# A change to a kernel

A Trainium2 kernel in raw Bass. Each change is traced through the code before it is run; then its result is given, and at the end why.

## The inputs

From the reference program:

~~~python
D_MODEL = 1024
BATCH = 1
SEQ = 512
DEPTH = 1
HEAD_DIM = 64
FOX_HEADS = 8
NSA_HEADS = 8
NSA_KV_GROUPS = 2
NSA_REP = NSA_HEADS // NSA_KV_GROUPS
CMP_BLOCK = 32
CMP_STRIDE = 16
CMP_HIDDEN = 256
SLC_BLOCK = 64
SLC_TOPK = 16
WINDOW = 512
Q_BLOCK = 128
REL_BUCKETS = 32
REL_MAX_DIST = 128
D_FF = 4 * D_MODEL
RMS_EPS = 1e-6
NEG_INF = -1e30
FORCED_SCORE = 1e4
SCALE = HEAD_DIM ** -0.5
FOX_W = FOX_HEADS * HEAD_DIM
NSA_W = NSA_HEADS * HEAD_DIM
KV_W = NSA_KV_GROUPS * HEAD_DIM
IN_SPLITS = (FOX_W, FOX_W, FOX_W, FOX_HEADS,
             NSA_W, KV_W, KV_W, KV_W, KV_W, KV_W, KV_W, 3 * NSA_HEADS,
             D_MODEL, D_MODEL)
IN_WIDTH = sum(IN_SPLITS)
GRID_W = 64
CTX_LEN = 256
N_HEADS = 8
N_KV_HEADS = 2
HEAD_DIM_2 = 128
ROPE_THETA = 10000.0
CONV_DIM = 512
CONV_WIDTH = 31
FFN_DIM = 2816
FFN_CONV_WIDTH = 3
EPS = 1e-6
Q_DIM = N_HEADS * HEAD_DIM_2
KV_DIM = N_KV_HEADS * HEAD_DIM_2
IN_DIM = Q_DIM + 2 * KV_DIM + 2 * CONV_DIM + 2 * D_MODEL
def setup_inputs(seed=0):
    out = dict(first_inputs(seed))
    for name, value in second_inputs(seed + 1).items():
        if name != "x":
            out[name + "_2"] = value
    return out
def setup_inputs(seed=0):
    import zlib
    import numpy as np
    out = dict(_drawn_inputs(seed))
    spreads = {}
    factors = {'g_attn': 3.253,
     'cmp_pe_k': 6.225,
     'ctx_2': 8.0,
     'c_ctx_2': 3.549,
     'b_mod_2': 2.823,
     'norm1_g_2': 8.0,
     'q_norm_g_2': 8.0,
     'k_norm_g_2': 8.0,
     'conv_dw_b_2': 22.118,
     'conv_ln_g_2': 34.257,
     'conv_ln_b_2': 33.24,
     'norm2_g_2': 8.0,
     'ffn_dw_b_2': 23.131,
     'final_g_2': 9.161}
    for name, (base, spread) in spreads.items():
        noise = np.random.default_rng([zlib.crc32(name.encode()), seed]).standard_normal(out[name].shape)
        drawn = base * np.exp(spread * noise) if base else spread * noise
        out[name] = __import__('jax').numpy.asarray(drawn.astype(out[name].dtype))
    for name, factor in factors.items():
        out[name] = (out[name] * factor).astype(out[name].dtype)
    return out
~~~

## The kernel

This version passes the check below. Parts that the changes do not touch are left out, as marked.

~~~python
from contextlib import ExitStack
import numpy as np
import concourse.bass as bass
from concourse import mybir
F32 = mybir.dt.float32
F32R = mybir.dt.float32r
ALU = mybir.AluOpType
ACT = mybir.ActivationFunctionType
AX = mybir.AxisListType.X
P = 128
T = 512
D = 1024
KT = D // P
NT = T // P
FOX_PAIRS = 4
# ... lines 16 to 19 left out
CW = 32
FF = 4 * D
CTX = 256
H2, KV2 = 8, 2
# ... lines 24 to 33 left out
RING = 4
AHEAD = 2
REL_W = 639
C_ID, C_ONE, C_ROW, C_EPS, C_MASK, C_FOLD, C_COS, C_SIN = 0, 128, 256, 257, 264, 392, 456, 968
# ... lines 38 to 50 left out
GROUPS += [("kv2", 4), ("glu", 8), ("q2", 8), ("gate2", 16), ("attn_out", 8), ("conv_out", 4), ("out2", 8)]
HID = [8, 8, 6]
for _c in range(3):
    GROUPS += [(f"up_{_c}", 2 * HID[_c]), (f"down_{_c}", 8)]
PROJ = ["kc", "vc", "q0", "q1", "q2", "q3", "k0", "k1", "k2", "k3", "low", "c0", "v0", "v1", "c1", "v2", "v3", "c2",
# ... lines 56 to 66 left out
BASE, PANELS = {}, 0
for _n, _w in GROUPS:
    BASE[_n] = PANELS
    PANELS += _w
COUNT = dict(GROUPS)
def build(nc, a, out):
# ... lines 73 to 76 left out
    def place(name, shape, dt, at=None):
        n = int(np.prod(shape[1:]))
        n = (n + 7) // 8 * 8
        if at is None:
            at = mark["at"]
            mark["at"] += n
        assert at + n <= room, (name, at, n, room)
        return nc.alloc_sbuf_tensor_at(name, list(shape), dt, offset=base0 + 4 * at)
    raw = place("raw", [P, RING, 8, P], F32)
    w_hi = place("w_hi", [P, RING, 8, P], F32R)
    w_lo = place("w_lo", [P, RING, 8, P], F32R, 0)
# ... lines 88 to 90 left out
    X = place("X", [P, KT, T], F32)
# ... lines 92 to 96 left out
    sq_acc = place("sq_acc", [P, T], F32)
# ... lines 98 to 116 left out
    cmp_at = pool + 16896
    pt_hi = place("pt_hi", [P, 1280], F32R, cmp_at)
    pt_lo = place("pt_lo", [P, 1280], F32R, cmp_at + 1280)
    bias = place("bias", [P, 2, T], F32, spare)
    hsum = place("hsum", [P, 2, 256], F32, spare + 1024)
    sb = [place(f"sb{n}", [P, 1280], F32, at)
          for n, at in enumerate((rstd_at, rstd_at + 1280, cmp_at + 3584))]
    nqs = place("nqs", [P, 8, T], F32R, x_at)
    HALF = [slice(0, 64), slice(64, 128)]
    CMP_ROWS = [slice(0, CW), slice(CW, 2 * CW)]
    o_hi_of = [t[:].rearrange("p (k h) n -> p k h n", h=2)[:, :, 0, :] for t in (qs, nqs)]
    o_lo_of = [t[:].rearrange("p (k h) n -> p k h n", h=2)[:, :, 1, :] for t in (qs, nqs)]
    kd = [place(f"kd{n}", [P, 2, T], F32R, at) for n, at in enumerate((cst_at + C_COS, cmp_at + 2560))]
    blk_f = place("blk_f", [P, 16, 64], F32, cmp_at)
    blk = [place(f"blk{j}", [P, 16, 2, 64], F32R, cmp_at + 1024 + 2048 * j) for j in range(2)]
# ... lines 132 to 136 left out
    nq_v = place("nq_v", [P, T], F32, cmp_at)
    w2k = place("w2k", [P, 2, P], F32, tmp_at + 1024)
    w2v = place("w2v", [P, 2, 64], F32, tmp_at + 1280)
    lf_a = place("lf_a", [8, T], F32, rstd_at)
# ... lines 141 to 143 left out
    r_mask = place("r_mask", [8, 640], F32, spare + 2816)
    rs1 = place("rs1", [P, T], F32, tmp_at + 1536)
    sm = {"at": small_at}
    def sml(name, shape, dt=F32):
        t = place(name, shape, dt, sm["at"])
# ... lines 149 to 155 stand in the diff
            return vs[:, :, 2 * j:2 * j + 2, part, :]
        return vns[:, j - 4, :, :, part, :]
    kc_hi = sml("kc_hi", [P, 2, CW], F32R)
    kc_lo = sml("kc_lo", [P, 2, CW], F32R)
    gate_t = sml("gate_t", [P, NT, 24])
    row_max = sml("row_max", [P, 3, 4])
    neg_max = sml("neg_max", [P, 3, 4])
# ... lines 163 to 165 left out
    p_cmp = [sml("p_cmp0", [P, NT, CW]), sml("p_cmp1", [P, NT, CW]), place("p_cmp2", [P, NT, CW], F32, cmp_at + 5376)]
    hid_c = place("hid_c", [P, 2, 64], F32, cmp_at + 5504)
# ... lines 168 to 186 left out
    q2_hi = place("q2_hi", [P, H2, T], F32R, pool)
    q2_lo = place("q2_lo", [P, H2, T], F32R, pool + 4096)
# ... lines 189 to 208 left out
    q_r = place("q_r", [P, H2, NT], F32, spare + 3600)
# ... lines 210 to 230 left out
    ps = nc.alloc_psum_tensor("ps", [P, 8, T], F32)
    scratch_c = nc.dram_tensor("scratch_c", (8, T), F32).ap()
    scratch_x = nc.dram_tensor("scratch_x", (P, KT, T), F32).ap()
    scratch_f = nc.dram_tensor("scratch_f", (H2, P, NT), F32).ap()
# ... lines 235 to 238 left out
    def sem(name):
        if name not in sems:
            sems[name] = nc.alloc_semaphore(name)
        return sems[name]
    landed = [sem(f"panel_landed_{s}") for s in range(RING)]
    hi_ready = sem("panel_hi_ready")
    lo_ready = sem("panel_lo_ready")
    used = sem("panel_used")
    bank_free = sem("bank_free")
# ... lines 248 to 257 left out
    chain_v, chain_s = sem("vector_step"), sem("scalar_step")
# ... lines 259 to 304 left out
        bank, at = ((1, 3 * P), (2, 0), (1, 0), (0, 0))[t]
# ... lines 306 to 343 left out
    UNITS, PAIRS = 2 * H2, KEYS2 // (2 * P)
    CONV_BANK = (2, 0, 2, 6)
    def s2(e):
        return ps[:, 0:3, :].rearrange("p b n -> p (b n)")[:, KEYS2 * e:KEYS2 * (e + 1)]
# ... lines 348 to 412 left out
    def _(gp):
# ... lines 414 to 516 left out
        for m in range(8):
            gp.wait_ge(bank_free, BASE["attn_out"] + m + 1 + 2)
            gp.dma_start(X[:, m, :], scratch_x[:, m, :]).then_inc(sem("x_moved"), 16)
    @block.scalar
    def _(act):
        step = {"n": 0}
        def split_hi(i, u, group):
# ... lines 524 to 526 left out
            act.activation(w_hi[:, slot], raw[:, slot], ACT.Copy).then_inc(hi_ready, 1)
        def chain(ins):
            ins.then_inc(chain_s, 1)
            step["n"] += 1
            act.wait_ge(chain_s, step["n"])
# ... lines 532 to 576 left out
        def panel_hi(n, b=KT):
            act.wait_ge(landed[n % RING], 16 * (n // RING + 1))
            act.wait_ge(used, n + 1)
            act.activation(w_hi[:, n % RING, 0:b, :], raw[:, n % RING, 0:b, :], ACT.Copy).then_inc(hi_ready, 1)
# ... lines 581 to 587 left out
        def first_hi(m):
            act.wait_ge(landed[m], 16)
            act.activation(w_hi[:, m], raw[:, m], ACT.Copy).then_inc(hi_ready, 1)
# ... lines 591 to 597 left out
        for f in range(KT):
            act.wait_ge(in_x[X_PART_OF[f]], 16 if f else 32)
            act.activation(h_hi[:, f, :], X[:, f, :], ACT.Copy, scale=vcol("g_attn", f)).then_inc(n_hi, 1)
            if f in (0, 2):
                act.wait_ge(sem(f"first_slices_{f}"), 16)
                act.activation(w_hi[:, 0:2, f:f + 2, :], raw[:, 0:2, f:f + 2, :], ACT.Copy).then_inc(sem("first_high"), 1)
            if f == 4:
                for n in range(2):
                    act.wait_ge(landed[n], 16)
                    act.activation(w_hi[:, n, 4:8, :], raw[:, n, 4:8, :], ACT.Copy).then_inc(sem("first_high"), 1)
# ... lines 608 to 656 left out
        def hi_turn(s, j):
# ... lines 658 to 664 left out
            act.activation(pt_hi[0:rows, at:at + w], ps[0:rows, 4 + r % 2, 0:w], ACT.Copy).then_inc(sem("pt_hi_done"), 1)
# ... lines 666 to 680 left out
        for n, name in enumerate(PROJ[2:], 2):
# ... lines 682 to 699 left out
            if name == "c0":
                act.wait_ge(sem("forget_z"), 1)
                chain(act.activation(lf_a[:], zf[:], ACT.Abs))
                chain(act.activation(lf_a[:], lf_a[:], ACT.Exp, scale=-1.0))
                act.activation(lf_a[:], lf_a[:], ACT.Ln, bias=cst[0:8, C_ONE:C_ONE + 1]).then_inc(sem("low_columns"), 1)
# ... lines 705 to 928 left out
        def q2_hi_part(m):
            act.wait_ge(sem("q_val"), 2 * m + 2)
            act.activation(q2_hi[:, m, :], tmp_v[:, m % 2, :], ACT.Copy).then_inc(sem("q_hi_done"), 1)
        panel_hi(BASE["q2"] + AHEAD)
        for m in range(H2):
            q2_out(m)
            if m + 1 < H2:
# ... lines 936 to 938 left out
        act.wait_ge(sem("q_aux"), H2)
        act.activation(q_r[:], ps[:, 7, 0:H2 * NT].rearrange("p (h t) -> p h t", t=NT), ACT.Sqrt, bias=eps128)\
# ... lines 941 to 948 left out
        def gate2_sigmoid(g):
            act.wait_ge(bank_free, BASE["gate2"] + g + 1 + 2)
            act.activation(z2[g], z2[g], ACT.Sigmoid).then_inc(sem("gate_sig"), 1)
        def exp2(w, e):
            if w >= UNITS:
# ... lines 954 to 960 stand in the diff
                           accum_out=row_sum[:, h % 2, t:t + 1]).then_inc(sem("exp2_done"), 1)
        def hi_turn2(w, j):
            if 0 <= w < UNITS:
                r = PAIRS * w + j
                act.wait_ge(sem("turned2"), r + 1)
# ... lines 966 to 968 left out
        def o2_hi(h):
            act.wait_ge(sem("o_normed"), h + 1)
            act.activation(q2_hi[:, h, :], o_n[:], ACT.Copy).then_inc(sem("o2_hi_done"), 1)
        for w in range(UNITS + 2):
# ... lines 973 to 976 left out
            if w == UNITS:
                gate2_sigmoid(0)
            if w >= UNITS - 2:
# ... lines 980 to 987 left out
            if w == UNITS:
# ... lines 989 to 992 left out
        for m in range(8):
            i, u = divmod(m, RING)
            split_hi(i, u, "attn_out")
# ... lines 996 to 1002 left out
            if m == 3:
                act.wait_ge(sem("ln_column"), 2)
                act.activation(rstd[:], ps[:, 4, :], ACT.Sqrt, scale=1.0 / (CONV_T * P), bias=eps).then_inc(sem("ln_rms"), 1)
            if m in (4, 5):
                for f in (2 * m - 8, 2 * m - 7):
                    act.wait_ge(sem("ln_scaled"), f + 1)
                    act.wait_ge(sem("yc_lo_done"), f - 1) if f > 1 else None
                    chain(act.activation(tmp_s[:, f % 2, :], tmp_v[:, f % 2, :], ACT.Silu, scale=vcol("ln_g", f),
# ... lines 1011 to 1085 left out
    def _(dve):
        step = {"n": 0}
        def chain(ins):
            ins.then_inc(chain_v, 1)
            step["n"] += 1
            dve.wait_ge(chain_v, step["n"])
        def split_lo(i, u, group):
            slot = (u + AHEAD) % RING
            dve.wait_ge(hi_ready, i * RING + (BASE[group] + u + AHEAD + 1))
            dve.tensor_tensor(w_lo[:, slot], raw[:, slot], w_hi[:, slot].bitcast(F32), ALU.subtract).then_inc(lo_ready, 1)
        def low_panel():
            n, low = AT["low"], slice(32, 64)
            dve.wait_ge(hi_ready, n + 1)
            dve.tensor_tensor(w_hi[:, n % RING, :, low], raw[:, n % RING, :, low], w_hi[:, n % RING, :, low].bitcast(F32),
                              ALU.subtract).then_inc(lo_ready, 1)
# ... lines 1101 to 1107 left out
        def panel_lo(n, also=0, b=KT):
            dve.wait_ge(hi_ready, n + 1)
            dve.tensor_tensor(w_lo[:, n % RING, 0:b, :], raw[:, n % RING, 0:b, :], w_hi[:, n % RING, 0:b, :].bitcast(F32),
                              ALU.subtract)\
               .then_inc(lo_ready, 1 + also)
        dve.sem_inc(used, RING)
# ... lines 1114 to 1119 stand in the diff
            dve.wait_ge(n_hi, f + 1)
            dve.scalar_tensor_tensor(h_lo[:, f, :], X[:, f, :], vcol("g_attn", f), h_hi[:, f, :].bitcast(F32),
                                     ALU.mult, ALU.subtract).then_inc(n_lo, 1)
            if f in (0, 2):
                two = (slice(0, P), slice(0, 2), slice(f, f + 2))
                dve.wait_ge(sem("first_high"), f // 2 + 1)
                dve.tensor_tensor(w_lo[two], raw[two], w_hi[two].bitcast(F32), ALU.subtract).then_inc(sem("first_low"), 1)
            if f == 4:
                for n in range(2):
                    dve.wait_ge(sem("first_high"), n + 3)
                    dve.tensor_tensor(w_lo[:, n, 4:8, :], raw[:, n, 4:8, :], w_hi[:, n, 4:8, :].bitcast(F32), ALU.subtract)\
                       .then_inc(sem("first_low"), 1)
        dve.sem_inc(lo_ready, 2)
        for f in range(KT):
            dve.wait_ge(n_sq, f + 1)
            if f == 0:
                dve.tensor_copy(sq_acc[:], tmp_v[:, 0, :]).then_inc(n_acc, 1)
            else:
                dve.wait_ge(n_acc, f)
                dve.tensor_tensor(sq_acc[:], sq_acc[:], tmp_v[:, f % 2, :], ALU.add).then_inc(n_acc, 1)
# ... lines 1140 to 1144 left out
        chain(dve.reciprocal(rs1[:], rs1[:]))
        def blk_raw(kv, part):
# ... lines 1147 to 1154 left out
            dst = blk_f[64 * par:64 * par + 64, :, CW * g:CW * g + NCB]
            dve.tensor_tensor(dst, src, rms, ALU.mult).then_inc(sem("blk_raw"), 1)
        def blk_place(kv):
            pe = vec[:, V_AT["pe_v" if kv else "pe_k"]:V_AT["pe_v" if kv else "pe_k"] + 16]
            dve.wait_ge(sem("blk_raw"), 4 * kv + 4)
            for g in range(2):
                dst = blk_f[:, :, CW * g:CW * g + NCB]
# ... lines 1162 to 1192 left out
        for n, name in enumerate(PROJ[2:NONE], 2):
# ... lines 1194 to 1199 left out
            if name == "s0":
                dve.wait_ge(sem("rows_turned"), 1)
                chain(dve.tensor_copy(gate_t[:], ps[:, 7, 0:P].rearrange("p (t h) -> p t h", h=32)[:, :, 8:32]))
                dve.tensor_scalar(gate_t[:, 0, 0:24:3], gate_t[:, 0, 0:24:3], cst[:, C_ROW:C_ROW + 1], None, ALU.mult)\
                   .then_inc(sem("gate_t_ready"), 1)
            if name == "low":
                dve.wait_ge(used, done(n))
                dve.tensor_tensor(low_v[:], ps[0:32, BANK[name], :], rs1[0:32, :], ALU.mult)
                chain(dve.tensor_tensor(low_l[:], ps[32:64, BANK[name], :], rs1[32:64, :], ALU.mult))
                dve.tensor_tensor(low_v[:], low_v[:], low_l[:], ALU.add).then_inc(sem("proj_val"), 1)
                dve.wait_ge(sem("proj_val"), ORDER["low"] + 1)
                dve.tensor_scalar(zf[:], low_v[0:8, :], bf[:, 0:1], None, ALU.add).then_inc(sem("forget_z"), 1)
# ... lines 1212 to 1214 left out
                BETWEEN[name]()
            if name in SPLITS and name != "n3":
                proj_low(name)
            if name == "v1":
                dve.wait_ge(sem("forget_z"), 1)
# ... lines 1220 to 1226 stand in the diff
            if name == "q2":
                dve.wait_ge(in_small, 64)
                dve.wait_ge(sem("rel_out"), 1)
                dve.scalar_tensor_tensor(r8[:, 0:T], ps[0:8, 5, :], S8, r_mask[:, 0:T], ALU.mult, ALU.add)\
                   .then_inc(sem("rel_rows"), 1)
                dve.scalar_tensor_tensor(r8[:, T:640], ps[0:8, 6, 0:P], S8, r_mask[:, T:640], ALU.mult, ALU.add)\
                   .then_inc(sem("rel_rows"), 1)
            if name == "n1":
                dve.wait_ge(sem("compressed_hi"), 1)
                dve.tensor_tensor(kc_lo[:], ps[:, 6, P:P + 2 * CW].rearrange("p (g c) -> p g c", g=2), kc_hi[:].bitcast(F32),
# ... lines 1237 to 1245 left out
        def score(s, t):
# ... lines 1247 to 1260 left out
            dve.tensor_tensor_reduce(out=buf, in0=score_ps(s, t, w), in1=add, scale=-1.0 / S8, scalar=3e38,
                                     op0=ALU.add, op1=ALU.min, accum_out=neg_max[:, s % 3, t:t + 1])\
               .then_inc(sem("scored"), 1)
        def normalize_factor(s):
# ... lines 1265 to 1269 left out
            chain(dve.reciprocal(f, row_sum[:, s % 3, :]))
            if b is not None:
                head = p + NSA_PAIRS * half
                f2 = factor2[:, s % 3, :]
                chain(dve.tensor_tensor(f2, f, gate_t[:, :, 3 * head + b], ALU.mult))
                f = f2
            if kind == "cmp":
                p = p_cmp[big_of[s]]
                dve.tensor_tensor(p[:], p[:], f.unsqueeze(2).to_broadcast([P, NT, CW]), ALU.mult).then_inc(sem("normed"), 1)
# ... lines 1279 to 1287 left out
        def lo_turn(s, j):
# ... lines 1289 to 1293 left out
            low = pt_hi[CMP_ROWS[1], at:at + w] if inst[s][0] == "cmp" else pt_lo[:, at:at + w]
            dve.tensor_tensor(low, ps[0:rows, 4 + r % 2, 0:w],
                              pt_hi[0:rows, at:at + w].bitcast(F32), ALU.subtract).then_inc(sem("pt_lo_done"), 1)
        def o_lo(s):
# ... lines 1298 to 1301 left out
            hi, lo = o_hi_of[p // FOX_PAIRS], o_lo_of[p // FOX_PAIRS]
# ... lines 1303 to 1305 left out
            dve.tensor_tensor(lo[r, p % 4, :], o_sum[r, :], hi[r, p % 4, :].bitcast(F32), ALU.subtract)\
# ... lines 1307 to 1321 left out
        def gate_at(s, *slots):
            for n in slots:
                if (s, n) in GATE_ENDS:
                    gate_out(GATE_ENDS[s, n])
        def beside_first(s):
# ... lines 1327 to 1329 left out
            else:
                dve.wait_ge(sem("compressed_hi"), 2)
                for r in CMP_ROWS:
                    ins = dve.tensor_tensor(vcs[r, :, 1, :], ps[0:CW, 7, P:2 * P].rearrange("p (g d) -> p g d", g=2),
                                            vcs[0:CW, :, 0, :].bitcast(F32), ALU.subtract)
                ins.then_inc(sem("compressed_lo"), 1)
        def gate_low(s):
            for g in gates_ended(s) if s < NI + 2 else []:
                panel_lo(BASE["gate"] + g + AHEAD)
        def fox_step(s):
            score(s, 0)
# ... lines 1341 to 1351 stand in the diff
            normalize_tiles(s - 1, (2,))
            lo_turn(s - 2, 2)
            lo_turn(s - 2, 3)
            normalize_tiles(s - 1, (3,))
            gate_at(s, 3)
            o_lo(s - 3)
            score(s, 3)
            gate_at(s, 4)
            gate_low(s)
        def cmp_step(s):
# ... lines 1362 to 1364 left out
            gate_at(s, 0)
            score(s, 0)
            score(s, 1)
            gate_at(s, 1)
# ... lines 1369 to 1372 left out
            gate_at(s, 2)
# ... lines 1374 to 1377 left out
            gate_at(s, 3)
            gate_low(s)
        def slc_step(s):
            score(s, 0)
            lo_turn(s - 2, 0)
            gate_at(s, 0)
# ... lines 1384 to 1386 left out
            gate_at(s, 1)
            normalize_factor(s - 1)
            gate_at(s, 2)
            score(s, 2)
            gate_at(s, 3)
# ... lines 1392 to 1398 left out
        def win_step(s):
            gate_at(s, 0)
# ... lines 1401 to 1404 left out
            gate_at(s, 1)
# ... lines 1406 to 1408 left out
            gate_at(s, 2)
# ... lines 1410 to 1419 left out
            gate_at(s, 3)
# ... lines 1421 to 1442 left out
        for m in range(8):
# ... lines 1444 to 1448 left out
            chain(dve.tensor_tensor(tmp_s[:, 1, :], ps[:, b + 1, :], gate_z[m + 8][:], ALU.mult))
# ... lines 1450 to 1453 left out
        def add_squares(group, name, also=None):
            k = NORMS[name]
            def total_of(f):
                dve.wait_ge(n_sq, 8 * k + f + 1)
                if f == 0:
                    dve.tensor_copy(sq_acc[:], tmp_s[:, 0, :]).then_inc(n_acc, 1)
                else:
                    dve.wait_ge(n_acc, 8 * k + f)
                    dve.tensor_tensor(sq_acc[:], sq_acc[:], tmp_s[:, f % 2, :], ALU.add).then_inc(n_acc, 1)
# ... lines 1463 to 1470 left out
        def square_sum(name, at, c):
            dve.wait_ge(n_sq, SQ_BASE[name] + at + 1)
            if at == 0:
                dve.tensor_copy(sq_acc[:, c], tmp_s[:, 0, c]).then_inc(n_acc, 1)
            else:
                dve.wait_ge(n_acc, SQ_BASE[name] + at)
                dve.tensor_tensor(sq_acc[:, c], sq_acc[:, c], tmp_s[:, at % 2, c], ALU.add).then_inc(n_acc, 1)
# ... lines 1478 to 1589 left out
        def both_sums(f):
            k = NORMS["norm2"]
            dve.wait_ge(n_sq, 8 * k + f + 1)
            if f == 0:
                dve.tensor_copy(sq_acc[:], tmp_s[:, 0, :]).then_inc(n_acc, 1)
                dve.wait_ge(sem("plain_square"), 1)
                dve.tensor_copy(rstd[:], tmp_v[:, 0, :]).then_inc(sem("plain_sum"), 1)
            else:
                dve.wait_ge(n_acc, 8 * k + f)
                dve.tensor_tensor(sq_acc[:], sq_acc[:], tmp_s[:, f % 2, :], ALU.add).then_inc(n_acc, 1)
# ... lines 1600 to 1627 left out
        def diagonal(name, dst):
            dve.wait_ge(n_rms, SUMS[name] + 1)
            chain(dve.reciprocal(r_col[:], r_col[:]))
            dve.tensor_tensor(dst.rearrange("p (t q) -> p t q", q=P), cst[:, C_ID:C_ID + P].unsqueeze(1).to_broadcast([P, NT, P]),
                              r_col[:].unsqueeze(2).to_broadcast([P, NT, P]), ALU.mult).then_inc(sem("diagonal"), 1)
        diagonal("norm2", sq_acc[:])
# ... lines 1634 to 1657 left out
        def k_tail(n):
            dve.wait_ge(sem("h_rms"), n + 1)
            if n == 0:
                chain(dve.reciprocal(kc_sq[:], kc_sq[:]))
# ... lines 1662 to 1664 left out
            chain(dve.reciprocal(k_sq[:, n - 1, :], k_sq[:, n - 1, :]))
        def k_turn(n):
            u = n - 1
            chain(dve.tensor_tensor(k_rot[:, u, :], k_rot[:, u, :], cst[:, C_SIN:C_SIN + T], ALU.mult))
            chain(dve.tensor_tensor(k_g[:, u, :], k_g[:, u, :], cst[:, C_COS:C_COS + T], ALU.mult))
            chain(dve.tensor_tensor(k_g[:, u, :], k_g[:, u, :], k_rot[:, u, :], ALU.add))
# ... lines 1671 to 1722 left out
        def q2_low(m):
            dve.wait_ge(sem("q_hi_done"), m + 1)
            dve.tensor_tensor(q2_lo[:, m, :], tmp_v[:, m % 2, :], q2_hi[:, m, :].bitcast(F32), ALU.subtract)\
               .then_inc(sem("q_lo_done"), 1)
        panel_lo(BASE["q2"] + AHEAD)
        for m in range(H2):
            q2_tail(m)
# ... lines 1730 to 1741 stand in the diff
                dve.wait_ge(sem("pt2_hi_done"), r + 1)
                dve.tensor_tensor(pt2_lo[:, r % 2, :], ps[:, 4 + r % 2, :], pt2_hi[:, r % 2, :].bitcast(F32), ALU.subtract)\
                   .then_inc(sem("pt2_lo_done"), 1)
        def factor2_of(w):
            if w >= UNITS or w % 2 == 0:
                return
            h = w // 2
            dve.wait_ge(sem("exp2_done"), 2 * (w + 1))
# ... lines 1750 to 1758 left out
        def o2_lo(h):
            dve.wait_ge(sem("o2_hi_done"), h + 1)
            dve.tensor_tensor(q2_lo[:, h, :], o_n[:], q2_hi[:, h, :].bitcast(F32), ALU.subtract).then_inc(sem("o2_done"), 1)
# ... lines 1762 to 1770 left out
        def taps_at(w, n):
            conv_taps(sum(c for at, c in TAPS_AT.items() if at < (w, n)), TAPS_AT.get((w, n), 0))
        def ln_sums():
            dve.wait_ge(sem("conv_step"), CONV_T * DVE_TAPS)
            dve.wait_ge(sem("o_normed"), H2)
            chain(dve.tensor_tensor(sq_acc[:], conv[:, 0, :], conv[:, 1, :], ALU.add))
            chain(dve.tensor_tensor(sq_acc[:], sq_acc[:], conv[:, 2, :], ALU.add))
            dve.tensor_tensor(sq_acc[:], sq_acc[:], conv[:, 3, :], ALU.add).then_inc(sem("ln_summed"), 1)
        taps_at(-1, 0)
# ... lines 1780 to 1797 stand in the diff
                panel_lo(BASE["gate2"] + w + AHEAD)
            taps_at(w, 3)
            if w == UNITS + 1:
                ln_sums()
            if w >= 3 and w % 2 and w != UNITS - 1:
                o2_lo((w - 3) // 2)
        def ln_center():
            dve.wait_ge(sem("ln_column"), 1)
            chain(dve.tensor_scalar(rstd[:], ps[:, 4, :], 1.0 / (CONV_T * P), None, ALU.mult))
            for f in range(CONV_T):
                dve.tensor_tensor(conv[:, f, :], conv[:, f, :], rstd[:], ALU.subtract).then_inc(sem("ln_centered"), 1)
        def ln_squares():
            for f in range(CONV_T):
                dve.wait_ge(sem("ln_sq"), f + 1)
                if f == 0:
                    dve.tensor_copy(sq_acc[:], tmp_s[:, 0, :]).then_inc(sem("ln_sq_summed"), 1)
                else:
                    dve.wait_ge(sem("ln_sq_summed"), f)
                    dve.tensor_tensor(sq_acc[:], sq_acc[:], tmp_s[:, f % 2, :], ALU.add).then_inc(sem("ln_sq_summed"), 1)
# ... lines 1817 to 1824 left out
        for m in range(8):
            i, u = divmod(m, RING)
            split_lo(i, u, "attn_out")
            dve.wait_ge(used, done(BASE["attn_out"] + m))
# ... lines 1829 to 1834 left out
            if m == 3:
                dve.wait_ge(sem("ln_rms"), 1)
                chain(dve.reciprocal(rstd[:], rstd[:]))
# ... lines 1838 to 1849 left out
        for u in range(RING):
# ... lines 1851 to 1855 left out
            chain(dve.tensor_tensor(tmp_s[:], ps[:, b:b + 2, :], z2_two[u][:], ALU.mult))
# ... lines 1857 to 1859 left out
        for n in range(2):
            f = 2 * RING - 2 + n
            chain(dve.tensor_tensor(tmp_s[:, n, :], ps[:, b + n, :], z2_two[RING - 1][:, n, :], ALU.mult))
# ... lines 1863 to 1958 left out
    def _(pe):
        ident, ones = cst[:, C_ID:C_ID + P], cst[:, C_ONE:C_ONE + P]
        def panel(i, u, group, out, blocks, hi, lo, N=T, ready=None, last=True, first=True, free=None, at_four=None):
            if first:
                pe.wait_ge(lo_ready, i * RING + (BASE[group] + u + 1))
                pe.wait_ge(bank_free, i * RING + (BASE[group] + u + 1) if free is None else free)
            for b, k in blocks:
                if b == 4 and at_four:
                    at_four()
                if ready is not None and u == 0:
                    pe.wait_ge(*ready(k))
                start, stop = (b, k) == blocks[0], (b, k) == blocks[-1]
                pe.matmul(out, w_hi[:, u, b, :], hi[:, k, :N], start=start, stop=False)
                pe.matmul(out, w_hi[:, u, b, :], lo[:, k, :N], start=False, stop=False)
                ins = pe.matmul(out, w_lo[:, u, b, :], hi[:, k, :N], start=False, stop=stop)
                if stop and last:
                    ins.then_inc(used, 1)
        ALL = [(k, k) for k in range(KT)]
        def panels(group, ready=None, hi=h_hi, lo=h_lo, blocks=ALL, start=0):
            loop(pe, group, lambda i, u, ahead: panel(i, u, group, ps[:, u % 2, :], blocks, hi, lo, ready=ready), start)
        def half_panel(n, bank, half, hi=h_hi, lo=h_lo, blocks=ALL, ready=None, at_four=None):
            c, u = TOKENS[half], n % RING
            pe.wait_ge(lo_ready, n + 1) if half == 0 else None
            for b, k in blocks:
                if b == 4 and at_four:
                    at_four()
                if ready is not None:
                    pe.wait_ge(*ready(k))
# ... lines 1987 to 1991 left out
        def half_sum(name, half):
            pe.wait_ge(n_acc, SQ_BASE[name] + 8 + 4 * half)
            if name == "norm_ffn":
                for t in range(2 * half, 2 * half + 2):
                    ins = pe.matmul(ps[:, 4, t:t + 1], sq_acc[:, t * P:(t + 1) * P], ones[:, 0:1], start=True, stop=True,
                                    skip_group_check=True)
                ins.then_inc(n_sum, 1)
                return
            pe.matmul(ps[:, 4, TOKENS[half]], ones, sq_acc[:, TOKENS[half]], start=True, stop=True).then_inc(n_sum, 1)
# ... lines 2001 to 2004 left out
        def by_halves(group, name, ready, hi, lo, blocks):
            for m in range(4):
                panel(0, m, group, ps[:, m % 2, :], blocks, hi, lo, ready=ready)
            for m in range(4, 8):
                pe.wait_ge(bank_free, BASE[group] + HALF_FREE[m])
                half_panel(BASE[group] + m, m - 4, 0, hi, lo, blocks, ready if m == 4 else None).then_inc(sem("half_out"), 1)
# ... lines 2011 to 2016 left out
        def column_sum(name, N):
            pe.wait_ge(n_acc, 8 * (NORMS[name] + 1))
            pe.matmul(ps[:, 4, :N], ones, sq_acc[:, :N], start=True, stop=True).then_inc(n_sum, 1)
# ... lines 2020 to 2023 left out
        def first_two():
            for k in range(KT):
# ... lines 2026 to 2031 left out
                for n in range(2):
                    out, hi, lo = ps[:, 2 + n, :], w_hi[:, n, k, :], w_lo[:, n, k, :]
# ... lines 2034 to 2045 left out
        def project(n, out, inside=None):
            pe.wait_ge(lo_ready, n + 1)
            for k in range(KT):
                hi, lo = w_hi[:, n % RING, k, :], w_lo[:, n % RING, k, :]
# ... lines 2050 to 2055 left out
        def project_low():
            n = AT["low"]
            pe.wait_ge(lo_ready, n + 1)
# ... lines 2059 to 2064 left out
        def first_sum():
            pe.wait_ge(in_c, 16)
            pe.wait_ge(n_acc, KT)
            pe.matmul(ps[:, 4, :], ones, sq_acc[:], start=True, stop=True, skip_group_check=True).then_inc(n_sum, 1)
# ... lines 2069 to 2085 left out
        def compress(n):
            kv, c = divmod(int(PROJ[n][1]), 4)
            pe.wait_ge(lo_ready, n + 1)
            pe.wait_ge(sem("blk_lo_done"), kv + 1)
            for j in range(4):
                both = blk[kv][:, 4 * c + j].rearrange("p a n -> p (a n)")
                for w in (w_hi, w_lo):
                    ins = pe.matmul(ps[:, 2 + kv, 0:256], both, w[:, n % RING, 2 * j:2 * j + 2, :].rearrange("p a n -> p (a n)"),
                                    start=c == 0 and j == 0 and w is w_hi, stop=c == 3 and j == 3 and w is w_lo)
# ... lines 2095 to 2139 left out
        def qk(s, t):
# ... lines 2141 to 2161 left out
            pe.matmul(out, q[:, c], kh[:, 0:w], start=True, stop=False, skip_group_check=True)
            ins = pe.matmul(out, q[:, c], kl[:, 0:w], start=False, stop=not fox, skip_group_check=True)
            if fox:
                ins = pe.matmul(out[:, w - P:w], cst_r[:, 0:P], cst_r[:, P:2 * P], start=False, stop=True,
                                skip_group_check=True)
            ins.then_inc(sem("qk_done"), 1)
        def turn_p(s, j):
# ... lines 2169 to 2175 left out
            if inst[s][0] == "cmp":
                for t in range(NT):
                    ins = pe.transpose(ps[0:CW, 4 + r % 2, t * P:(t + 1) * P], p_cmp[big_of[s]][:, t, :], ident)
# ... lines 2179 to 2183 left out
        def pv(s, j):
# ... lines 2185 to 2191 left out
            elif kind == "cmp":
                v = vcs[:, half]
# ... lines 2194 to 2197 left out
            if s == 0 and j == 0:
                pe.wait_ge(sem("compressed_lo"), 2)
            begin = head_start(s) and j == 0
            end = head_end(s) and j == turns(s)[-1]
            if begin and head_of(s) >= 2:
# ... lines 2203 to 2209 stand in the diff
            pe.matmul(out, v, pt_lo[0:rows, at:at + w], start=False, stop=end, skip_group_check=True)\
              .then_inc(sem("pv_done"), 1)
        def gate_fill(s, slot):
            if (s, slot) not in GATE_FILL:
                return
            g, k = GATE_FILL[s, slot]
            n = BASE["gate"] + g
            if k == 0:
                pe.wait_ge(lo_ready, n + 1)
                pe.wait_ge(bank_free, n + 2) if g else None
            hi, lo = w_hi[:, n % RING, k, :], w_lo[:, n % RING, k, :]
            pe.matmul(ps[:, 3, :], hi, h_hi[:, k, :], start=k == 0, stop=False, skip_group_check=True)
            pe.matmul(ps[:, 3, :], hi, h_lo[:, k, :], start=False, stop=False, skip_group_check=True)
            ins = pe.matmul(ps[:, 3, :], lo, h_hi[:, k, :], start=False, stop=k == KT - 1, skip_group_check=True)
# ... lines 2224 to 2229 left out
        def compressed_values():
            pe.wait_ge(sem("cmp_hidden"), 2)
            for g in range(2):
                for f in range(2):
                    ins = pe.matmul(ps[0:CW, 7, P + 64 * g:P + 64 * g + 64], hid_c[:, f, CW * g:CW * g + CW], w2v[:, f, :],
# ... lines 2235 to 2307 left out
        def branch_half(m, nsa, blocks):
            b, u = 2 * (m % 2) + nsa, m % RING
            for k in blocks:
                at = 4 * nsa + k
                pe.matmul(ps[:, b, :], w_hi[:, u, at, :], o_hi_of[nsa][:, k, :], start=k == 0, stop=False, skip_group_check=True)
                pe.matmul(ps[:, b, :], w_hi[:, u, at, :], o_lo_of[nsa][:, k, :], start=False, stop=False, skip_group_check=True)
                ins = pe.matmul(ps[:, b, :], w_lo[:, u, at, :], o_hi_of[nsa][:, k, :], start=False, stop=k == 3,
                                skip_group_check=True)
# ... lines 2316 to 2332 left out
        def last_turns():
            last = NI - 1
            pe.wait_ge(lo_ready, BASE["branch"] + 1)
# ... lines 2336 to 2360 left out
        for m in range(1, 8):
            pe.wait_ge(lo_ready, BASE["branch"] + m + 1)
# ... lines 2363 to 2366 left out
        for c in range(4):
            if c in (0, 3):
                for m in range(8):
# ... lines 2370 to 2373 left out
                    if c == 3 and m == 2:
                        pe.wait_ge(sem("ctx_acc"), KT)
                        pe.matmul(ps[:, 6, :CTX], ones, c_acc[:], start=True, stop=True).then_inc(sem("ctx_sum"), 1)
# ... lines 2377 to 2384 left out
        def spread(n, bank, diag):
            pe.wait_ge(sem("diagonal"), n)
            pe.matmul(ps[:, bank, :], ones, diag, start=True, stop=True, skip_group_check=True).then_inc(sem("factor_spread"), 1)
        def ctx_part(u, at_four=None):
            pe.wait_ge(lo_ready, BASE["kv2"] + u + 1)
# ... lines 2390 to 2400 left out
        def x_part(u, at_four=None):
            pe.wait_ge(sem("ctx_out"), 2)
            panel(0, u, "kv2", ps[:, 3 if u == 2 else 0, :], ALL, h_hi, h_lo, free=BASE["kv2"] + u, at_four=at_four)
        def x_pair():
            pe.wait_ge(lo_ready, BASE["kv2"] + 2)
            pe.wait_ge(bank_free, BASE["kv2"] + 2)
            for k in range(KT):
                pe.wait_ge(*normed("norm2")(k))
                for u in range(2):
                    out, hi, lo = ps[:, u, :], w_hi[:, u, k, :], w_lo[:, u, k, :]
                    pe.matmul(out, hi, h_hi[:, k, :], start=k == 0, stop=False, skip_group_check=True)
                    pe.matmul(out, hi, h_lo[:, k, :], start=False, stop=False, skip_group_check=True)
                    ins = pe.matmul(out, lo, h_hi[:, k, :], start=False, stop=k == KT - 1, skip_group_check=True)
                    if k == KT - 1:
                        ins.then_inc(used, 1)
        def k_aux(n):
            if n == 0:
                pe.wait_ge(sem("ctx_out"), KV2)
                pe.wait_ge(n_rms, SUMS["norm2"] + 1)
                pe.matmul(ps[:, 4, :], ones, kc_sq[:].rearrange("p u n -> p (u n)"), start=True, stop=True).then_inc(sem("h_aux"), 1)
# ... lines 2421 to 2425 left out
            pe.matmul(ps[:, 2 + 2 * u, :], ones, k_sq[:, u, :], start=True, stop=True).then_inc(sem("h_aux"), 1)
# ... lines 2427 to 2437 left out
        token_sums(sq_acc)
        ctx_part(1, lambda: spread(1, 4, sq_acc[:]))
# ... lines 2440 to 2450 left out
        for m in range(8):
# ... lines 2452 to 2455 left out
            panel(m // RING, m % RING, "glu", ps[:, 1 - m % 2, :], ALL, h_hi, h_lo, free=free if m else None)
# ... lines 2457 to 2461 left out
        def q_aux(m):
            pe.wait_ge(bank_free, BASE["q2"] + m + 1 + 2)
            for t in range(NT):
                ins = pe.matmul(ps[:, 7, NT * m + t:NT * m + t + 1], q_sq[:, m % 2, t * P:(t + 1) * P], ones[:, 0:1],
                                start=True, stop=True)
            ins.then_inc(sem("q_aux"), 1)
        def gate2_fill(g, k):
            n = BASE["gate2"] + g
            if k == 0:
                pe.wait_ge(lo_ready, n + 1)
                pe.wait_ge(bank_free, n + 2 if g else n + 1)
            hi, lo = w_hi[:, n % RING, k, :], w_lo[:, n % RING, k, :]
            pe.matmul(ps[:, 3, :], hi, h_hi[:, k, :], start=k == 0, stop=False)
            pe.matmul(ps[:, 3, :], hi, h_lo[:, k, :], start=False, stop=False)
            ins = pe.matmul(ps[:, 3, :], lo, h_hi[:, k, :], start=False, stop=k == KT - 1)
# ... lines 2477 to 2483 left out
        for m in range(H2 + 1):
            if m < H2:
                i, u = divmod(m, RING)
                panel(i, u, "q2", ps[:, 1 - u % 2, :], ALL, h_hi, h_lo, free=None if m else BASE["q2"])
            if m == H2:
# ... lines 2489 to 2497 left out
        def qk2(w, e):
            if w >= UNITS:
# ... lines 2500 to 2504 left out
                pe.wait_ge(sem("exp2_done"), 2 * w)
            pe.wait_ge(sem("q_lo_done"), h + 1)
            g, t = h // (H2 // KV2), 2 * (w % 2) + e
            c = slice(t * P, (t + 1) * P)
            for k0, k1 in S2_RUNS[e]:
                out = s2(e)[:, k0:k1]
                pe.matmul(out, q2_hi[:, h, c], k2_hi[:, g, k0:k1], start=True, stop=False, skip_group_check=True)
                pe.matmul(out, q2_hi[:, h, c], k2_lo[:, g, k0:k1], start=False, stop=False, skip_group_check=True)
                ins = pe.matmul(out, q2_lo[:, h, c], k2_hi[:, g, k0:k1], start=False, stop=True, skip_group_check=True)
# ... lines 2514 to 2518 left out
                pe.wait_ge(sem("exp2_done"), 2 * (w + 1))
# ... lines 2520 to 2526 left out
        def pv2(w, j):
# ... lines 2528 to 2532 left out
            g = h // (H2 // KV2)
            out = ps[:, 6 + h % 2, 2 * P * (w % 2):2 * P * (w % 2 + 1)]
            c = slice(g * P, (g + 1) * P)
            pe.wait_ge(sem("pt2_lo_done"), r + 1)
            for n in range(2):
                k, q = 2 * j + n, slice(2 * P * n, 2 * P * (n + 1))
                pe.matmul(out, v2_hi[:, k, c], pt2_hi[:, r % 2, q], start=k == 0, stop=False, skip_group_check=True)
# ... lines 2540 to 2565 stand in the diff
        pe.wait_ge(sem("yc_lo_done"), CONV_T)
        for u in range(RING):
            b = CONV_BANK[u]
            panel(0, u, "conv_out", ps[:, b, :], [(k, k) for k in range(4)], yc_hi, yc_lo, last=False,
                  free=None if u else BASE["conv_out"])
            panel(0, u, "conv_out", ps[:, b + 1, :], [(4 + k, k) for k in range(4)], yc_hi, yc_lo, first=False)
        by_halves("out2", "norm_ffn", lambda k: (bank_free, BASE["conv_out"] + k // 2 + 1 + 2) if k < 6 else (sem("last_merged"), k - 5), h_hi, h_lo, ALL)
        for m in range(4):
            pe.wait_ge(bank_free, BASE["up_0"] + m - 1)
            half_panel(BASE["up_0"] + m, m, 0, ready=(lambda k: (n_lo, 24 + k + 1)) if m == 0 else None,
# ... lines 2576 to 2578 left out
        for m in range(4):
            half_panel(BASE["up_0"] + m, m, 1, ready=(lambda k: (n_lo, 32 + k + 1)) if m == 0 else None).then_inc(used, 1)
        panels("up_0", start=1)
        for c in range(3):
            if c:
                panels(f"up_{c}")
            blocks, ready = [(k, k) for k in range(HID[c])], evacuated(f"up_{c}", 2)
            if c < 2:
                panels(f"down_{c}", ready, f_hi, f_lo, blocks)
            else:
                by_halves("down_2", "final2", ready, f_hi, f_lo, blocks)
# ... lines 2590 to 2598 left out
        for t, c in enumerate(ends):
            pe.matmul(ps[:, t, 0:1], sq_acc[:, c], ones[:, 0:1], start=True, stop=False, skip_group_check=True)
# ... lines 2601 to 2604 left out
        for t, c in enumerate(ends):
            ins = pe.matmul(ps[:, t, 0:1], tmp_s[:, 1, c], ones[:, 0:1], start=False, stop=True, skip_group_check=True)
# ... lines 2607 to 2613 left out
def host_layout(i):
# ... lines 2615 to 2646 left out
    part["attn_out"], part["out2"] = tiles(g["w_attn_out_2"][0]), tiles(g["w_out_2"][0])
    up, down, at = g["w_up_2"][0], g["w_down_2"][0], 0
# ... lines 2649 to 2719 left out
~~~

## The check

Each version is built for the chip and then run in the instruction-level simulator with its race detector on. The run must end, and the outputs must be finite and agree with the reference within bounds. A version can fail by a data race, a semaphore race, a deadlock, NaN or inf, wrong values, a read of memory that it has not written, or a refusal by the build. The simulator fills memory that was never written with NaN and refuses most reads of bytes that still belong to an earlier tile.

## Change 1, to the kernel above

~~~diff
--- before.py
+++ after.py
@@ -149,7 +149,7 @@
         sm["at"] += (int(np.prod(shape[1:])) + 7) // 8 * 8
         assert sm["at"] <= small_at + 632, (name, sm["at"] - small_at)
         return t
-    vcs = place("vcs", [2 * CW, 2, 2, 64], F32R, cmp_at + 5120)
+    vcs = place("vcs", [P, 2, 2, 64], F32R, cmp_at + 5120)
     o_sum = place("o_sum", [P, T], F32, spare + 1024)
     def v_part(j, part):
         if j < 4:
@@ -954,7 +954,7 @@
                 return
             if w >= 2 and e == 0:
                 act.wait_ge(sem("turned2"), PAIRS * (w - 1))
-            act.wait_ge(sem("neg_max2"), 2 * w + 2)
+            act.wait_ge(sem("neg_max2"), w + 1)
             h, t = w // 2, 2 * (w % 2) + e
             act.activation(probs[:, w % 2, e, :], s2(e), ACT.Exp, bias=neg_max[:, w % 2, e:e + 1],
                            scale=q_r[:, h, t:t + 1],
@@ -1114,6 +1114,7 @@
         dve.sem_inc(bank_free, 2)
         for b in range(3):
             dve.memset(p_cmp[b][:], 0.0)
+        dve.memset(vcs[2 * CW:P].rearrange("p g a d -> p (g a d)").bitcast(F32), 0.0)
         dve.memset(blk_f[:].rearrange("p j (g c) -> p (j g) c", c=CW)[:, :, NCB:CW], 0.0).then_inc(setup, 1)
         dve.wait_ge(in_x[0], 32)
         for f in range(KT):
@@ -1220,7 +1221,9 @@
                 dve.wait_ge(sem("low_columns"), 1)
                 chain(dve.scalar_tensor_tensor(zf[:], zf[:], 0.0, lf_a[:], ALU.min, ALU.subtract))
                 chain(dve.tensor_scalar(zf[:], zf[:], -S8, None, ALU.mult))
-                chain(dve.memset(lf_a[:], 1.0))
+                dve.memset(lf_a[:], 1.0).then_inc(sem("forget_z"), 1)
+            if name == "c1":
+                dve.wait_ge(sem("forget_z"), 2)
                 dve.tensor_tensor_scan(cum[:], lf_a[:], zf[:], 0.0, ALU.mult, ALU.add).then_inc(sem("c_summed"), 1)
             if name in TURN_AFTER:
                 v_out(TURN_AFTER[name])
@@ -1341,11 +1344,11 @@
             lo_turn(s - 2, 0)
             lo_turn(s - 2, 1)
             beside_first(s) if s < 2 else None
+            gate_at(s, 0, 1) if s != 1 else None
             o_add(s - 3)
-            gate_at(s, 0, 1) if s != 1 else None
             score(s, 1)
+            gate_at(s, 0, 1) if s == 1 else None
             score(s, 2)
-            gate_at(s, 0, 1) if s == 1 else None
             normalize_factor(s - 1)
             normalize_tiles(s - 1, (0, 1))
             gate_at(s, 2)
@@ -1730,12 +1733,14 @@
             if m + 1 < H2:
                 panel_lo(BASE["q2"] + m + 1 + AHEAD)
             q2_low(m)
-        def row_max2(w, e):
+        def row_max2(w):
             if w < UNITS:
                 dve.wait_ge(sem("qk2_done"), 2 * w + 2)
-                h, t, m = w // 2, 2 * (w % 2) + e, neg_max[:, w % 2, e:e + 1]
-                chain(dve.tensor_reduce(m, s2(e), AX, ALU.max, negate=True))
-                dve.tensor_tensor(m, m, q_r[:, h, t:t + 1], ALU.mult).then_inc(sem("neg_max2"), 1)
+                h, t, m = w // 2, 2 * (w % 2), neg_max[:, w % 2, 0:2]
+                for e in range(2):
+                    ins = dve.tensor_reduce(neg_max[:, w % 2, e:e + 1], s2(e), AX, ALU.max, negate=True)
+                chain(ins)
+                dve.tensor_tensor(m, m, q_r[:, h, t:t + 2], ALU.mult).then_inc(sem("neg_max2"), 1)
         def lo_turn2(w, j):
             if 0 <= w < UNITS:
                 r = PAIRS * w + j
@@ -1780,18 +1785,19 @@
         dve.wait_ge(sem("q_rms"), 1)
         chain(dve.reciprocal(q_r[:], q_r[:]))
         for w in range(UNITS + 2):
-            taps_at(w, 0) if w < UNITS else None
+            taps_at(w, 0) if w <= 12 else None
             lo_turn2(w - 1, 0)
             lo_turn2(w - 1, 1)
+            taps_at(w, 0) if 12 < w < UNITS else None
             if w == UNITS:
                 o2_lo(H2 - 2)
                 taps_at(w, 0)
-            row_max2(w, 0)
-            row_max2(w, 1)
+            row_max2(w)
+            lo_turn2(w - 1, 2) if w >= 13 else None
             if w >= 3 and w % 2:
                 o_norm((w - 3) // 2)
             taps_at(w, 1)
-            lo_turn2(w - 1, 2)
+            lo_turn2(w - 1, 2) if w < 13 else None
             factor2_of(w)
             taps_at(w, 2)
             if w < 16:
@@ -2203,7 +2209,7 @@
                 pe.wait_ge(sem("o_summed"), head_of(s) - 1)
             pe.wait_ge(sem("pt_lo_done"), r + 1)
             if kind == "cmp":
-                pe.matmul(out, v, pt_hi[0:2 * CW, at:at + w], start=begin, stop=end, skip_group_check=True)\
+                pe.matmul(out, v, pt_hi[:, at:at + w], start=begin, stop=end, skip_group_check=True)\
                   .then_inc(sem("pv_done"), 1)
                 return
             pe.matmul(out, v, pt_hi[0:rows, at:at + w], start=begin, stop=False, skip_group_check=True)
@@ -2540,26 +2546,44 @@
                 pe.matmul(out, v2_hi[:, k, c], pt2_lo[:, r % 2, q], start=False, stop=False, skip_group_check=True)
                 ins = pe.matmul(out, v2_lo[:, k, c], pt2_hi[:, r % 2, q], start=False, stop=k == 5, skip_group_check=True)
             ins.then_inc(sem("pv2_done"), 1)
+        def attn_heads(m, heads):
+            n = BASE["attn_out"] + m
+            for k in heads:
+                if k == 0:
+                    pe.wait_ge(lo_ready, n + 1)
+                    pe.wait_ge(bank_free, BASE["attn_out"] + 1)
+                pe.wait_ge(sem("o2_done"), k + 1)
+                hi, lo = w_hi[:, n % RING, k, :], w_lo[:, n % RING, k, :]
+                pe.matmul(ps[:, m, :], hi, q2_hi[:, k, :], start=k == 0, stop=False, skip_group_check=True)
+                pe.matmul(ps[:, m, :], hi, q2_lo[:, k, :], start=False, stop=False, skip_group_check=True)
+                ins = pe.matmul(ps[:, m, :], lo, q2_hi[:, k, :], start=False, stop=k == H2 - 1, skip_group_check=True)
+                if k == H2 - 1:
+                    ins.then_inc(used, 1)
         for w in range(UNITS + 1):
             turn_p2(w - 1, 0)
             turn_p2(w - 1, 1)
             qk2(w, 0)
             qk2(w, 1)
+            attn_heads(0, range(0, 3)) if w == UNITS else None
             gate2_run(w, 0)
             pv2(w - 1, 0)
             gate2_run(w, 1)
             turn_p2(w - 1, 2)
+            attn_heads(0, range(3, 6)) if w == UNITS else None
             gate2_run(w, 2)
             pv2(w - 1, 1)
             gate2_run(w, 3)
             pv2(w - 1, 2)
             gate2_run(w, 4)
-        for m in range(8):
+        attn_heads(0, (6,))
+        attn_heads(1, range(0, 6))
+        attn_heads(0, (7,))
+        pe.wait_ge(sem("ln_summed"), 1)
+        pe.matmul(ps[:, 4, :], ones, sq_acc[:], start=True, stop=True).then_inc(sem("ln_column"), 1)
+        attn_heads(1, range(6, 8))
+        for m in range(2, 8):
             i, u = divmod(m, RING)
-            panel(i, u, "attn_out", ps[:, u % 2, :], ALL, q2_hi, q2_lo, ready=lambda k: (sem("o2_done"), k + 1))
-            if m == 0:
-                pe.wait_ge(sem("ln_summed"), 1)
-                pe.matmul(ps[:, 4, :], ones, sq_acc[:], start=True, stop=True).then_inc(sem("ln_column"), 1)
+            panel(i, u, "attn_out", ps[:, u % 2, :], ALL, q2_hi, q2_lo)
             if m == 2:
                 pe.wait_ge(sem("ln_sq_summed"), CONV_T)
                 pe.matmul(ps[:, 4, :], ones, sq_acc[:], start=True, stop=True).then_inc(sem("ln_column"), 1)
~~~

### Trace

1. Hunks in order.
   - `vcs` grows from 64 to 128 partitions at `cmp_at + 5120`.
   - The scalar wait on `neg_max2` changes from `2 * w + 2` to `w + 1`.
   - A setup `memset` zeroes `vcs[64:128]`.
   - The `lf_a` memset now increments `forget_z`, and the scan moves from `v1` to `c1`.
   - `fox_step` moves `gate_at` around `o_add` and `score`.
   - `row_max2` handles both halves and increments `neg_max2` once.
   - `taps_at(w, 0)` and `lo_turn2(w - 1, 2)` move for late w.
   - The compressed `pv` matmul reads 128 rows of `pt_hi`.
   - `attn_heads` replaces panels 0 and 1 of `attn_out` (PSUM banks 0 and 1, `used`, `bank_free`, `o2_done`), with the `ln_column` matmul placed among them.

2. Space of `vcs`. Per partition it holds 2·2·64 = 256 words, so cmp_at+5120 to 5376. `blk[1]` covers 3072 to 5120, `p_cmp2` begins at 5376 and `hid_c` at 5504. Only the partition count grew, and none of these printed neighbours overlaps. Some tile placements are left out. The memset starts at partition 64, and its flattened view of 256 words is contiguous.

3. Does anything order the memset before the PE read? It precedes the `setup` increment and the later vector writes of `vcs`, whose last one increments `compressed_lo`. PE waits for `compressed_lo` 2 before the first `pv`. The skill page on PSUM and queues calls the vector queue strict FIFO, and the increment sits on a later vector instruction. The write goes through an F32 bitcast into a tile that an F32R matmul reads. Zero has the same bits in both, but the Trainium skill does not say whether the build demands an F32R producer. That stays a residual risk.

4. Are rows 64:128 of `pt_hi` finite at a compressed `pv`? A NaN there would survive multiplication by zero. `beside_first(s) if s < 2` stands in `fox_step`, which makes the first instances fox. For those, `lo_turn` reads `pt_hi[0:rows, at:at + w]` with full-height `pt_lo[:, at:at + w]`, so rows is 128. Triangular widths 512 + 384 + 256 + 128 equal the tile's 1280 columns. The exact `at` lines are left out. Independently, the same bytes were filled on all 128 partitions through `blk_f` (columns 0 to 1024) and `blk[0]` (from 1024), with compression finished before `compressed_lo`. The old contents are finite either way, and the product with zero rows is zero.

5. Does the taller read open a new hazard? It covers the same columns as the old rows 0:64. Any full-height writer of those columns also writes rows 0:64, so it already had to be ordered against this matmul through `pv_done`. Rows 64:128 were written by an older scalar instruction than the one whose result feeds `pt_lo_done`. The operands now both have 128 contraction rows: `v = vcs[:, half]` and `pt_hi[:, at:at + w]`. No race appears.

6. `neg_max2` count. w = 0: one increment, scalar waits 1. w = 7: value 8, wait 8. w = 15: value 16, wait 16. The increment follows both halves, so e = 0 and e = 1 may share it. Overwriting slot w % 2 needs `exp2(w-2)` finished: `row_max2(w)` waits `qk2_done` 2w+2, and `qk2(w)` waits `exp2_done` 2w. That covers it.

7. Is the first reduce visible to the multiply? The skill's vector page warns that DRAIN does not make a same-engine read-after-write safe, and that a semaphore does. `chain(ins)` waits for the second reduce, and the first is older in the FIFO and has another full reduce after it. The `low` branch of the passing code has the same shape: unchained `low_v`, chained `low_l`, then a read of both. The two reduces write different columns. `neg_max[:, w % 2, 0:2]` and `q_r[:, h, t:t + 2]` are both [128, 2], with t = 0 or 2 inside NT = 4. Values match the old ones.

8. `forget_z`. The first increment comes at `low`, with scalar and vector both waiting for 1. The second comes after vector has waited on `low_columns`, which scalar raises after its own wait. Waits for 1 therefore cannot be met by the wrong increment. At `c1` the value 2 covers the memset, and `zf` was chained. The order in `PROJ` is v0, v1, c1, so the memset precedes the scan. Could a consumer of `c_summed` block `c1`? The consumer lines are left out, as are those at the top of the vector loop, so no cycle is shown.

9. `fox_step`. Could PE need `o_add(s-3)` to reach the gate end? PE's `pv` for instance s-2 with head h waits `o_summed` ≥ h-1, meaning head h-2 is summed. Head h-1 ends no later than s-3, so head h-2 ends no later than s-4, and its `o_add` belongs to the previous step. Step s = 1 now runs the gate before `score(1, 2)`, while other steps already ran it before `score(s, 1)`. The PE slot order is left out. No cycle follows from the printed lines.

10. Late w of the vector loop. At w = 13, `lo_turn2(12, 2)` now precedes `o_norm(5)`. PE reaches `turn_p2(12, 2)` after `pv2(12, 0)`, which starts head 6 in bank 6 and needs at most head 4 normalised, done at w = 11. Banks alternate by r, and r-2 has been drained by `lo_turn2(12, 0)`. At w = 15 the same holds for head 7. At w = 17 the call is guarded off by `w < UNITS`. Where scalar issues `o2_hi` relative to its turns is left out. `taps_at(w, 0)` still runs before `taps_at(w, 1)` and once per w, so its prefix sum is unchanged.

11. `attn_heads(0, 0..2)` at w = 16 writes bank 0. Is scalar still reading the scores of w = 15 there? Before it, `turn_p2(15, 0)` executes `pe.wait_ge(sem("exp2_done"), 2 * (w + 1))`, which is 32 and covers every exponential. The reductions precede those. Banks 0 and 1 are therefore free, while gates use 3, turns 4 and 5, and `pv2` 6 and 7. A `start` in bank 0 or 1 clears only its own bank's bits, so the interleaving is harmless.

12. Its waits. `lo_ready` for panels 0 and 1 comes from `panel_lo(BASE["gate2"] + w + AHEAD)` at w = 14 and 15. Their slots need gates 12 and 13 used. `bank_free` BASE+1 needs gate 14 released. If gate 14 ended inside step 16 this would hang; the `gate2_run` table is left out. `o2_done` up to 6 arrives by w = 13, value 7 at w = 16, value 8 at w = 17.

13. Panel 1 used to wait BASE+2, which is gate 15 leaving bank 3. Bank 1 does not depend on that. Panel 2 still waits BASE+3, meaning output 0 has left bank 0. `used` rises for panel 0, then panel 1, in PE order. Could the `ln_column` matmul cause a cycle? `ln_sums` needs `o_normed` 8, for which the last PE work is `pv2(15, 2)`, already issued. Bank 4 last held r = 46, whose subtraction PE awaited in `pv2(15, 1)`. Dropping `ready` for m ≥ 2 is safe because `o2_done` 8 was already met.

14. Weighing. No certain fault was found. The remaining doubts, in order, are a hang through hidden positions (`c_summed`, gate 14, scalar's `o2_hi`), then a build objection to the bitcast zero write. The riskiest new access is the write of bank 0 during step 16, closed by the `exp2_done` wait of 32 in `turn_p2(15, 0)`. The forecast is that the version passes.

Verdict before the run: it passes the check (chance of passing: 77 in 100).

### Result

The version passed the check. It also gave the right result on a Trainium2 chip.

## Why change 1 passed

A near version failed with a data race:

~~~text
PsumBankConflict: PSUM bank conflict (core 0): Activation READ(ps) and the earlier DVE READ(ps) both use PSUM bank 1, partitions 0-31, and nothing orders them: the earlier instruction is DVE instruction #1237 and engine Activation is only synchronized with DVE instructions through #1236.
Prior Instruction I-5586 : DVE TensorReduce out=[dt.float32@neg_max_107_set+1:[[12, 128], [1, 1]]] in=[dt.float32@ps_set+768:[[4096, 128], [1, 768]]] op=AluOpType.max axis=AxisListType.X negate=True  update:S[vector_step]++1
[cut]
~~~

From that version to this one:

~~~diff
--- before.py
+++ after.py
@@ -955,5 +955,5 @@
             if w >= 2 and e == 0:
                 act.wait_ge(sem("turned2"), PAIRS * (w - 1))
-            act.wait_ge(sem("neg_max2"), w + 2 if w else e + 1)
+            act.wait_ge(sem("neg_max2"), w + 1)
             h, t = w // 2, 2 * (w % 2) + e
             act.activation(probs[:, w % 2, e, :], s2(e), ACT.Exp, bias=neg_max[:, w % 2, e:e + 1],
@@ -1740,10 +1740,6 @@
                 for e in range(2):
                     ins = dve.tensor_reduce(neg_max[:, w % 2, e:e + 1], s2(e), AX, ALU.max, negate=True)
-                    if w == 0:
-                        chain(ins)
-                        dve.tensor_tensor(m[:, e:e + 1], m[:, e:e + 1], q_r[:, h, e:e + 1], ALU.mult).then_inc(sem("neg_max2"), 1)
-                if w:
-                    chain(ins)
-                    dve.tensor_tensor(m, m, q_r[:, h, t:t + 2], ALU.mult).then_inc(sem("neg_max2"), 1)
+                chain(ins)
+                dve.tensor_tensor(m, m, q_r[:, h, t:t + 2], ALU.mult).then_inc(sem("neg_max2"), 1)
         def lo_turn2(w, j):
             if 0 <= w < UNITS:
~~~

The fragile place is the shared `neg_max2` increment. `s2(e)` slices 768 columns at `KEYS2 * e`; the message shows `ps_set+768` with 768 columns. `s2(0)` is therefore columns 0 to 767 and `s2(1)` 768 to 1535, while a bank holds 512. Bank 1 (512 to 1023) belongs to both halves.

In the near version, at w = 0, the multiply after the first reduce raised `neg_max2` to 1, and scalar waited only for `e + 1` = 1. The exponential of half 0 could read bank 1 while the reduce of half 1 read it too. The message names that pair: an Activation READ against DVE TensorReduce #1237, with Activation synchronized only through #1236, likely the half-0 multiply.

Here `row_max2` issues both reduces, then `chain(ins)`, then one multiply carrying the increment. `act.wait_ge(sem("neg_max2"), w + 1)` cannot pass before both reads end. The kernel before the change had the same protection through `2 * w + 2`. The deciding rule is in the PSUM skill page and agrees with the message: two engines on one bank and quadrant collide, reads against reads included, even at disjoint columns.

The trace in hindsight. The forecast was right. Step 6 decided it: it recounted 1, 8 and 16 and noted "The increment follows both halves". It justified this by counts and by reuse of `neg_max`, and never saw that the two score halves share bank 1, so the real risk closed by the right line for an incomplete reason. The build accepted the bitcast zero write of step 3, and the run ended, so the hang doubts of steps 8, 9 and 12 are settled. Steps 4, 8, 9, 10 and 12 leaned partly on left-out lines, and step 11 placed the `exp2_done` wait in `turn_p2`, whose header is not printed.

To carry over. When per-half semaphore increments are merged or split around PSUM reads, map each half to its 512-column banks. If one bank and quadrant spans both halves and nothing else orders the two engines there, the other engine may start on either half only after the reads of both have completed, even when every access is a read.
